# A change to a kernel

A Trainium2 kernel in raw Bass. Each change is traced through the code before it is run; then its result is given, and at the end why.

## The inputs

From the reference program:

~~~python
D_MODEL = 1024
BATCH = 1
SEQ = 512
DEPTH = 2
CTX_LEN = 256
GRID_W = 64
HEAD_DIM = 64
ROPE_BASE = 10000.0
EPS = 1e-6
NEG_INF = -1e30
GDN_HEADS = D_MODEL // 128
GDN_DIM = 64
GDN_CHUNK = 64
SHORT_CONV = 3
DIFF_HEADS = D_MODEL // 256
DIFF_DIM = 64
DIFF_VDIM = 2 * DIFF_DIM
Q_BLOCK = 128
SWA_HEADS = D_MODEL // 128
SWA_KV_HEADS = 2
SWA_GROUP = SWA_HEADS // SWA_KV_HEADS
SWA_WINDOW = 128
SWA_BLOCK = 128
HY_CH = D_MODEL // 2
HY_ORDER = 2
HY_BANDS = 16
HY_EMB = 1 + 2 * HY_BANDS
HY_HID = 64
HY_MIN_DECAY = math.log(1e-2) / 1.5
HY_MAX_DECAY = math.log(1e-2) / 0.3
D_FF = ((8 * D_MODEL // 3 + 127) // 128) * 128
FFN_CONV = 3
N_MOD = 6
AB_SPLITS = (3 * GDN_HEADS * GDN_DIM, GDN_HEADS * GDN_DIM, 2 * GDN_HEADS, 2 * GDN_HEADS,
             DIFF_HEADS * 2 * DIFF_DIM, DIFF_HEADS * 2 * DIFF_DIM, DIFF_HEADS * DIFF_VDIM)
AB_OUT = GDN_HEADS * GDN_DIM + DIFF_HEADS * DIFF_VDIM
CD_OUT = SWA_HEADS * HEAD_DIM + HY_CH
~~~

The reference program's inputs, by name, type and shape:

~~~text
x: float32 [1, 512, 1024]
c: float32 [1, 1024]
ctx: float32 [1, 256, 1024]
c_ctx: float32 [1024]
w_mod: float32 [2, 1024, 6144]
b_mod: float32 [2, 6144]
norm_g: float32 [2, 4, 1024]
ffn_w_up: float32 [2, 1024, 5632]
ffn_conv: float32 [2, 3, 5632]
ffn_w_down: float32 [2, 2816, 1024]
ab_w_in: float32 [1, 1024, 3616]
ab_w_out: float32 [1, 1024, 1024]
gdn_conv: float32 [1, 3, 1536]
gdn_a_log: float32 [1, 2, 8]
gdn_dt_bias: float32 [1, 2, 8]
gdn_norm_g: float32 [1, 64]
diff_lambda: float32 [1, 4, 64]
diff_norm_g: float32 [1, 128]
cd_w_in: float32 [1, 1024, 2304]
cd_w_out: float32 [1, 1024, 1024]
swa_sink: float32 [1, 8]
hy_conv: float32 [1, 3, 1536]
hy_w1: float32 [1, 33, 64]
hy_b1: float32 [1, 64]
hy_w2: float32 [1, 64, 64]
hy_b2: float32 [1, 64]
hy_w3: float32 [1, 64, 2048]
hy_freq: float32 [1, 2, 64]
hy_bias: float32 [1, 2, 512]
~~~

## The kernel

This version passes the check below. Parts that the changes do not touch are left out, as marked.

~~~python
import math
from contextlib import ExitStack
import numpy as np
import concourse.bass as bass
from concourse import mybir
F32 = mybir.dt.float32
ALU = mybir.AluOpType
ACT = mybir.ActivationFunctionType
AX = mybir.AxisListType
D = 1024
KT = D // 128
N_X, N_Z = 512, 256
N_ALL = N_X + N_Z
TX, TZ = N_X // 128, N_Z // 128
TT = TX + TZ
D_FF = 2816
FT = D_FF // 128
EPS = 1e-6
HEAD = 64
# ... lines 20 to 42 left out
    def put(name, a, rows=128):
# ... lines 44 to 46 left out
    rot = np.zeros((128, 128))
# ... lines 48 to 64 left out
    both = lambda a: np.tile(a, (2, 1))
# ... lines 66 to 95 left out
    lo, hi = math.log(1e-2) / 1.5, math.log(1e-2) / 0.3
# ... lines 97 to 102 left out
class Core:
    def __init__(self, nc, a, ctx):
        self.nc, self.a, self.ctx = nc, a, ctx
        self.at = 0
        self.mem = ctx.enter_context(nc.sbuf_tensor("mem", [128, 53200], F32))
        self.ps = ctx.enter_context(nc.psum_tensor("banks", [128, 8, 512], F32))
        self.table, self.tab = self.room(TABLE_COLS), {}
# ... lines 110 to 113 left out
        self.rows = self.mem[:, self.at - TT * D:self.at]
# ... lines 115 to 119 left out
        self.gates = self.room(4 * D).rearrange("p (v u d) -> p v u d", v=2, u=2)
        self.ht = self.room(KT * N_ALL)
# ... lines 122 to 125 left out
        self.loads, self.range_of, self.issued, self.used = [], {}, 0, {}
# ... lines 127 to 134 left out
    def plan(self, name, views):
        self.range_of[name] = (len(self.loads), len(self.loads) + len(views))
        self.loads += views
# ... lines 138 to 141 left out
        lo, hi = self.range_of[stage]
# ... lines 143 to 159 left out
        lo = self.range_of[stage][0]
# ... lines 161 to 164 left out
    def arrived(self, pe, n):
        pe.wait_ge(self.slot_in[n % RING], 16 * (n // RING + 1))
def chain(eng, sem):
    count = [0]
    def link(ins):
        count[0] += 1
        ins.then_inc(sem, 1)
        eng.wait_ge(sem, count[0])
    return link
def stage(c):
    c.stage_n += 1
    c.used = {}
# ... lines 177 to 181 left out
    def sem(name):
        c.spent.append(c.nc.alloc_semaphore(f"{name}_{n}"))
        return c.spent[-1]
# ... lines 185 to 192 left out
def hy_tap(c, t, tile):
    return c.cols[:, 1, 88 + 12 * t + tile:89 + 12 * t + tile]
# ... lines 195 to 199 left out
class Modulation:
    LOADS = 6 * 4
    def __init__(self, c, l):
        self.c, self.l = c, l
        o = c.arena_size - 3072
        self.mod, self.bias = c.arena[:, o:o + 1536], c.arena[:, o + 1536:o + 3072]
        self.gain = c.small[:, 0:512]
        self.weights = c.arena[:, o - 2048:o].rearrange("p (k n) -> p k n", k=2)
# ... lines 208 to 246 left out
def ht_view(c):
    return c.ht.rearrange("p (k t) -> p k t", k=KT)
def token_tile(c, t):
    return c.x[:, t, :] if t < TX else c.z[:, t - TX, :]
def plan_all(c):
    a = c.a
    ktiles = lambda w: w.rearrange("(k p) n -> p k n", p=128)
    chunks = lambda w, n=256: [ktiles(w)[:, :, i:i + n] for i in range(0, w.shape[1], n)]
    down = lambda w: [ktiles(w)[:, h * 11:(h + 1) * 11, i:i + 128] for i in range(0, D, 128) for h in range(2)]
    by_pairs = lambda w, parts: [ktiles(w)[:, 11 * h + lo:11 * h + hi, i:i + 256]
                                 for i in range(0, D, 256) for lo, hi in parts for h in range(2)]
    def up(w):
        both = chunks(w, 128)
        return [both[i] for n in range(FT) for i in (n, FT + n)]
    mods = lambda w: [ktiles(w)[:, k:k + 2, i * D:(i + 1) * D] for i in range(6) for k in range(0, KT, 2)]
    ab, cd = a["ab_w_in"][0], a["cd_w_in"][0]
    c.plan("mod0", mods(a["w_mod"][0])[0:8])
    c.plan("diff_qk", chunks(ab[:, 2080:3104]))
    c.plan("diff_v", chunks(ab[:, 3104:3616]))
    c.plan("gdn_qkv", chunks(ab[:, 0:1536], 128))
    c.plan("gdn_gate", chunks(ab[:, 1536:2048], 128))
    c.plan("ab_out", chunks(a["ab_w_out"][0]))
# ... lines 269 to 276 stand in the diff
    c.plan("up1", up(a["ffn_w_up"][1]))
    c.plan("down1", by_pairs(a["ffn_w_down"][1], DownPairs.PARTS) * 2)
def convolve(c, link, y, px, pz, z, tap):
    v = c.nc.vector
# ... lines 281 to 295 left out
def diff_attention(c):
    nc = c.nc
    st, sem = stage(c)
# ... lines 299 to 303 left out
    raw = out[:, 0:4, :]
# ... lines 305 to 311 left out
    n_units = len(units)
    place = lambda u: units[u][1] * TT + units[u][0]
    scale = HEAD ** -0.5
# ... lines 315 to 318 left out
    turn = flat[:, 3072:3072 + N_ALL]
# ... lines 320 to 322 left out
    with st, nc.Block() as block:
# ... lines 324 to 326 left out
        dve_chain, bank_shared, turned_x = sem("dve_chain"), sem("bank_shared"), sem("turned_x")
# ... lines 328 to 389 left out
        def _(act):
# ... lines 391 to 404 left out
            def keep(u):
                act.wait_ge(valued, u + 1)
                nc.scalar.activation(by_unit[:, place(u), :], valued_at, ACT.Copy,
                                     scale=inverse[:, u % 4, 0:1]).then_inc(kept, 1)
# ... lines 409 to 486 left out
    st, sem = stage(c)
# ... lines 488 to 490 left out
    n_pairs, n_conv, n_norm = 8, 6, 4
    lo = c.range_of["gdn_qkv"][0]
    assert c.range_of["gdn_gate"][0] == lo + 2 * n_conv
    fast = FastPairs(c, lo, N_ALL, (c.arena[:, 0:1536], c.arena[:, 1536:3072], c.arena[:, o:o + 1536]), tuple(range(6)))
    sums = c.ps[:, 6:8, :].rearrange("p b n -> p (b n)")
    def raw(i, part):
        n = 2 * i + part + (2 if i < n_conv else 0)
        return qkv[:, n, :] if n < 2 * n_conv else gate[:, n - 2 * n_conv + (2 if i < n_conv else 0), :]
# ... lines 499 to 555 left out
            def middle(i, part):
                n = 2 * i + part
                act.wait_ge(whole, 7 * i + 6 + part)
                if i:
                    act.wait_ge(convolved, n - 1)
                f(qkv[:, n, :], raw(i, part), ACT.Identity, scale=gdn_tap(c, 1, n)).then_inc(drained, 1)
# ... lines 562 to 602 left out
            def join_tokens():
                v.tensor_tensor(fast.t1, fast.b12, fast.b11, ALU.subtract).then_inc(tokens_joined, 1)
                dve.wait_ge(tokens_joined, 1)
                v.tensor_tensor(fast.t2, fast.b22, fast.t1, ALU.subtract).then_inc(tokens_joined, 1)
# ... lines 607 to 624 left out
            def add_up(i, to, one, name):
                dve.wait_ge(strassen, 7 * i + fast.ORDER.index(name) + 1)
                v.tensor_tensor(to, one, fast.out(i, name), ALU.add).then_inc(whole, 1)
# ... lines 628 to 672 left out
    st, sem = stage(c)
# ... lines 674 to 676 left out
    bank = lambda g, what: c.ps[:, 4 * (g % 2) + what, :]
# ... lines 678 to 738 left out
        self.kd, self.Y, self.S, self.T, self.X, self.D = (take(2) for _ in range(6))
# ... lines 740 to 742 left out
def delta_rule(c):
    nc = c.nc
    st, sem = stage(c)
# ... lines 746 to 748 left out
    half = lambda ap, r: ap[:, 256 * r:256 * r + 256]
# ... lines 750 to 752 left out
    rows = lambda name, s: small(c, name)[:, 8 * s:8 * s + 8].unsqueeze(2).to_broadcast([128, 8, 64])
# ... lines 754 to 763 left out
    GR, LEVEL, REC, OUT = 0, (1, 2), (3, 4), 5
    blocks = [(p, pa, slice(64 * p, 64 * p + 64)) for p in range(4) for pa in halves]
    both = [(pa, slice(64 * n, 64 * n + 64)) for n in range(8) for pa in halves]
# ... lines 767 to 1048 left out
            def turn(s, n):
                dve.wait_ge(level_sb[s % 2], DVE_STEPS * (s // 2) + 5 + 3 * n)
                v.transpose(m.X[s % 2], m.D[s % 2]).then_inc(level_sb[s % 2], 1)
# ... lines 1052 to 1134 left out
    st, sem = stage(c)
# ... lines 1136 to 1181 left out
def mix_and_up_programs(c, l, z, name, src, sem):
# ... lines 1183 to 1187 left out
    unit_banks, turn_banks = ((0, 1, 2, 3), ((4, 5), (6, 7))) if z else ((0, 2, 4, 6), ((1, 3), (5, 7)))
    out_lo, up_lo = c.range_of[name][0], c.range_of[f"up{l}"][0]
    ht = ht_view(c)
    hidden, o = ffn_hidden(c)
    n_all = N_X + z
# ... lines 1193 to 1198 left out
    early, late = ((0, N_X), (N_X, N_ALL)) if z else ((0, 256), (256, N_X))
    begun = 1 if z else 2
    fast = UpPairs(c, up_lo, begun, n_all, hidden, c.arena[:, o:c.arena_size])
    product, act_out, dve_out, squared = (sem(n) for n in ("product", "act_out", "dve_out", "squared"))
    summed, rooted, scaled_branch, added = (sem(n) for n in ("summed", "rooted", "scaled_branch", "added"))
    norm_rooted, scaled, turned, act_norm, dve_norm = (sem(n) for n in ("norm_rooted", "scaled", "turned",
                                                                      "act_norm", "dve_norm"))
    act_chain, up_product, drained, convolved, gated, done, dve_chain = \
        (sem(n) for n in ("act_chain", "up_product", "drained", "convolved", "gated", "done", "dve_chain"))
    strassen, copied, whole, weights_joined, tokens_joined, hidden_joined = \
        (sem(n) for n in ("strassen", "copied", "whole", "weights_joined", "tokens_joined", "hidden_joined"))
# ... lines 1210 to 1294 left out
        square_link, link = chain(act, squared), chain(act, act_chain)
# ... lines 1296 to 1335 left out
        def middle(n, half):
            act.wait_ge(whole, 7 * (n - begun) + 6 + half)
            if half:
                act.wait_ge(done, n)
            elif n > begun:
                act.wait_ge(convolved, 2 * (n - 1) + 1)
            dst = gbuf if half else hidden[:, n, :]
            f(dst[:, 0:n_all], fast.raw(n, half), ACT.Identity, scale=middle_tap(n, half)).then_inc(drained, 1)
# ... lines 1344 to 1366 left out
    def vector(dve, between):
        v = nc.vector
        link = chain(dve, dve_chain)
# ... lines 1370 to 1388 left out
        def scale(i):
            dve.wait_ge(norm_rooted, i + 1)
            link(v.reciprocal(norm_rstd[:, i:i + 1], norm_rstd[:, i:i + 1]))
            v.tensor_scalar(y[:, i % 4, :], token_tile(c, i), norm_rstd[:, i:i + 1], None, ALU.mult).then_inc(scaled, 1)
# ... lines 1393 to 1415 left out
        def multiply(n):
            dve.wait_ge(gated, n + 1)
            v.tensor_tensor(hidden[:, n, 0:n_all], hidden[:, n, 0:n_all], gbuf[:, 0:n_all], ALU.mult).then_inc(done, 1)
        def join_tokens():
            dve.wait_ge(act_norm, len(tiles))
            dve.wait_ge(dve_norm, len(tiles))
            v.tensor_tensor(fast.t1, fast.b12, fast.b11, ALU.subtract).then_inc(tokens_joined, 1)
            dve.wait_ge(tokens_joined, 1)
            v.tensor_tensor(fast.t2, fast.b22, fast.t1, ALU.subtract).then_inc(tokens_joined, 1)
            dve.wait_ge(tokens_joined, 2)
            v.tensor_tensor(fast.t4, fast.b21, fast.t2, ALU.subtract).then_inc(tokens_joined, 1)
# ... lines 1427 to 1429 left out
        def join_weights(n):
            i = n - begun
            s1, s2, s4 = fast.sums(n)
# ... lines 1433 to 1442 left out
        def add_up(i, to, one, name):
            dve.wait_ge(strassen, 7 * i + fast.ORDER.index(name) + 1)
            v.tensor_tensor(to, one, fast.out(i, name), ALU.add).then_inc(whole, 1)
        def convolve_pair(n, half):
            dve.wait_ge(drained, per * 2 * begun + 2 * (n - begun) + half + 1)
            raw = fast.raw(n, half)
            convolve(c, link, gbuf if half else hidden[:, n, :], raw, raw[:, N_X:n_all], z,
                     lambda t: ffn_tap(c, l, t, n + half * FT)).then_inc(convolved, 1)
        def join_hidden(n):
            k = n - FT // 2
            if z == 0 and k >= 0:
                (a11, a21), (a12, a22) = (DownPairs.tokens(c, row) for row in (k, n))
                s1, s2, s4 = DownPairs.sums(c, k)
                dve.wait_ge(done, n + 1)
                v.tensor_tensor(s1, a21, a22, ALU.add).then_inc(hidden_joined, 1)
                dve.wait_ge(hidden_joined, 4 * k + 1)
                v.tensor_tensor(s2, s1, a11, ALU.subtract).then_inc(hidden_joined, 1)
                v.tensor_tensor(a21, a11, a21, ALU.subtract).then_inc(hidden_joined, 1)
                dve.wait_ge(hidden_joined, 4 * k + 2)
                v.tensor_tensor(s4, a12, s2, ALU.subtract).then_inc(hidden_joined, 1)
        join_tokens()
        for n in range(begun):
# ... lines 1465 to 1467 left out
            for half in range(2):
                dve.wait_ge(drained, per * (2 * n + half + 1))
                bank = 4 * (n % 2) + 2 * half
                convolve(c, link, gbuf if half else hidden[:, n, :], c.ps[:, bank, :], c.ps[:, bank + 1, :], z,
                         lambda t: ffn_tap(c, l, t, n + half * FT)).then_inc(convolved, 1)
                if half == 0 and n:
                    multiply(n - 1)
        for n in range(begun, FT):
# ... lines 1476 to 1482 left out
            dve.wait_ge(copied, i + 1)
# ... lines 1484 to 1486 left out
            dve.wait_ge(whole, 7 * i + 1)
            add_up(i, value_rows[0], gate_rows[1], "p7")
            dve.wait_ge(whole, 7 * i + 3)
            add_up(i, value_rows[1], value_rows[0], "p5")
            add_up(i, gate_rows[1], gate_rows[1], "p5")
            dve.wait_ge(whole, 7 * i + 5)
# ... lines 1493 to 1500 left out
    def gathered(pe):
        pe.wait_ge(whole, 7 * (FT - begun))
    def complete(pe):
        pe.wait_ge(done, FT)
# ... lines 1505 to 1508 left out
    st, sem = stage(c)
# ... lines 1510 to 1519 left out
            scalar(act)
        @block.vector
        def _(dve):
            vector(dve, lambda: None)
# ... lines 1524 to 1533 stand in the diff
        self.t3 = self.b12
    def out(self, i, name):
        q = (7 * i + self.ORDER.index(name)) % len(self.bank_order)
        return self.c.ps[:, self.bank_order[q], 0:self.half]
    def weights(self, n, half):
        return self.c.slot(self.lo + 2 * n + half, KT, 128)
# ... lines 1540 to 1545 stand in the diff
                           (4, 5, 6, 7, 0, 1, 2, 3) if begun == 1 else (1, 3, 5, 7, 0, 2, 4, 6))
        self.n_all, self.hidden = n_all, hidden
        self.value = room[:, 0:2 * N_ALL].rearrange("p (b t) -> p b t", b=2)
    def raw(self, n, half):
        if half:
            return self.value[:, n % 2, 0:self.n_all]
        return self.hidden[:, n + 1, 0:self.n_all] if n + 1 < FT else self.c.small[:, 0:self.n_all]
def ffn_hidden(c):
    return c.arena[:, 0:FT * N_ALL].rearrange("p (k t) -> p k t", k=FT), FT * N_ALL
class Spread:
    def __init__(self, c, l, sem):
        self.c, self.l, self.m = c, l, Modulation(c, l)
        self.turned, self.columns, self.gate_rows, self.gate, self.gates_dve, self.gates_act = (
            sem(n) for n in ("columns_turned", "columns", "gate_rows", "gate", "gates_dve", "gates_act"))
# ... lines 1560 to 1590 left out
    def turn_gate(self, pe, n, w, r, banks):
# ... lines 1592 to 1594 left out
        else:
            pe.wait_ge(self.gates_dve, n)
            pe.wait_ge(self.gates_act, n)
# ... lines 1598 to 1602 left out
    def keep_gate_dve(self, dve, n, w, r, banks):
        c = self.c
        dve.wait_ge(self.gate, n + 1)
        for g in range(2):
            last = c.nc.vector.tensor_copy(c.gates[:, w, r, 256 * g:256 * g + 256], c.ps[:, banks[g], 0:256])
        last.then_inc(self.gates_dve, 1)
    def keep_gate_act(self, act, n, w, r, banks):
        c = self.c
        act.wait_ge(self.gate, n + 1)
        for g in range(2, 4):
            last = c.nc.scalar.activation(c.gates[:, w, r, 256 * g:256 * g + 256], c.ps[:, banks[g], 0:256], ACT.Copy)
        last.then_inc(self.gates_act, 1)
class RowChain:
    def __init__(self, c, sem, n_chunks, ht=None, y=None):
        self.c, self.ht = c, ht
# ... lines 1618 to 1628 left out
    def branch_root(self, act, i):
        act.wait_ge(self.summed, i + 1)
        self.c.nc.scalar.activation(self.rstd[:, i:i + 1], self.rstd[:, i:i + 1], ACT.Sqrt, bias=EPS,
                                    scale=1.0 / D).then_inc(self.rooted, 1)
# ... lines 1633 to 1642 left out
    def norm_root(self, act, i, ready=None):
# ... lines 1644 to 1648 left out
        c.nc.scalar.activation(self.norm_rstd[:, i:i + 1], norm_squares(c)[:, i:i + 1], ACT.Sqrt, bias=EPS,
                               scale=1.0 / D).then_inc(self.norm_rooted, 1)
    def scale(self, dve, i):
        v = self.c.nc.vector
        dve.wait_ge(self.norm_rooted, i + 1)
        v.reciprocal(self.norm_rstd[:, i:i + 1], self.norm_rstd[:, i:i + 1]).then_inc(self.norm_inverted, 1)
        dve.wait_ge(self.norm_inverted, i + 1)
        v.tensor_scalar(self.y[:, i, :], token_tile(self.c, i), self.norm_rstd[:, i:i + 1], None,
                        ALU.mult).then_inc(self.scaled, 1)
    def turn(self, pe, i, banks, depth=1):
# ... lines 1659 to 1667 left out
    def modulate_act(self, act, i, banks):
        c = self.c
        act.wait_ge(self.turned, i + 1)
        r = int(i >= TX)
        for k in range(4):
            last = c.nc.scalar.activation(self.ht[:, k, i * 128:(i + 1) * 128], c.ps[:, banks[0], k * 128:(k + 1) * 128],
                                          ACT.Identity, scale=c.coef[:, 0, 0, r, k:k + 1], bias=c.coef[:, 0, 1, r, k:k + 1])
        last.then_inc(self.act_norm, 1)
    def modulate_dve(self, dve, i, banks):
        c = self.c
        dve.wait_ge(self.turned, i + 1)
        r = int(i >= TX)
        for k in range(4, KT):
            last = c.nc.vector.tensor_scalar(self.ht[:, k, i * 128:(i + 1) * 128],
                                             c.ps[:, banks[1], (k - 4) * 128:(k - 3) * 128],
                                             c.coef[:, 0, 0, r, k:k + 1], c.coef[:, 0, 1, r, k:k + 1], ALU.mult, ALU.add)
        last.then_inc(self.dve_norm, 1)
class Down:
    CHUNKS, BANKS = 8, 4
    def __init__(self, c, sem, rows, side, pairs):
        self.c, self.rows, self.side, self.pairs = c, rows, side, pairs
        self.lo = c.range_of["down0"][0]
        self.units = [(j, t) for j in range(self.CHUNKS) for t in range(TX, TT)]
        self.product, self.act_out, self.dve_out = sem("down_product"), sem("down_act_out"), sem("down_dve_out")
        for n, (j, t) in enumerate(self.units):
            for h in range(2):
                c.used[self.lo + 2 * j + h] = (self.product, n + 1)
# ... lines 1695 to 1727 left out
class DownPairs:
    PARTS = ((0, 6), (6, 11))
    ORDER = ("p1", "p2", "p6", "p5", "p7", "p3", "p4")
    FREED = {"p6": 1, "p2": 2, "p7": 3, "p5": 5, "p3": 6, "p4": 7}
    STEPS, PER_GROUP, LOADS = 8, 4, "down1"
    def __init__(self, c, sem, rows):
        self.c, self.rows, self.n_parts = c, rows, len(self.PARTS)
        self.lo = c.range_of[self.LOADS][0]
        names = ("pairs_product", "pairs_copied", "pairs_whole", "pairs_joined")
        self.product, self.copied, self.whole, self.joined = (sem(n) for n in names)
# ... lines 1738 to 1747 left out
    def sums(c, k):
        hidden = ffn_hidden(c)[0]
        z = c.z.rearrange("p t d -> p (t d)")
        o = _TABLE["cos"][0] + 256 * (k - 8)
        last = z[:, 256 * k:256 * k + 256] if k < 8 else c.table[:, o:o + 256]
        return [ap.rearrange("p (g t) -> p g t", g=2) for ap in (hidden[:, k, N_X:N_ALL], hidden[:, FT // 2 + k, N_X:N_ALL], last)]
# ... lines 1754 to 1758 left out
        lo, hi = self.PARTS[q % self.n_parts]
        n = hi - lo
        (b11, b12), (b21, b22) = ([self.c.slot(self.lo + 2 * q + h, n, 256)[:, :, at:at + 128] for at in (0, 128)] for h in range(2))
        t1, t2, t4 = (ap[:, 0:128 * n].rearrange("p (k n) -> p k n", k=n) for ap in self.weight_sums(q))
# ... lines 1763 to 1771 left out
        b11, b12, b21, b22, t1, t2, t4 = self.parts(q)
# ... lines 1773 to 1780 left out
    def out(self, name):
        return self.c.ps[:, self.ORDER.index(name), 0:128]
    def step(self, pe, s, complete=None):
        c, group = self.c, s // self.PER_GROUP
        for part in range(self.n_parts):
# ... lines 1786 to 1815 left out
        at = 256 * (s % self.PER_GROUP) + 128 * j
# ... lines 1817 to 1824 left out
        def add_up(to, one, name):
            dve.wait_ge(*self.done(s, name))
            self.c.nc.vector.tensor_tensor(to, one, self.out(name), ALU.add).then_inc(self.whole, 1)
# ... lines 1828 to 1846 left out
class FirstDownPairs(DownPairs):
    PARTS = ((0, 4), (4, 8), (8, 11))
    LOADS = "down0x"
    def __init__(self, c, sem, rows, side):
# ... lines 1851 to 1855 left out
        late, gate, spare = c.ht[:, 4 * D:6 * D], c.gates[:, 0].rearrange("p u d -> p (u d)"), c.arena[:, FT * N_ALL:]
        whole = lambda ap: [ap[:, 128 * lo:128 * hi] for lo, hi in self.PARTS]
# ... lines 1858 to 1861 left out
    def part_rows(self, b, h, group, part):
        lo, hi = self.PARTS[part]
        at = 256 * group + 128 * b
        return self.hidden[:, 11 * h + lo:11 * h + hi, at:at + 128]
    def part_sums(self, i, group, part):
        lo, hi = self.PARTS[part]
# ... lines 1868 to 1870 left out
    def row(self, b, k, group):
        return self.hidden[:, k, 256 * group + 128 * b:256 * group + 128 * b + 128]
    def row_sum(self, i, k, group):
        part = k // 4
        return self.part_sums(i, group, part)[:, k - self.PARTS[part][0], :]
    def join_rows(self, dve, group, part):
# ... lines 1877 to 1879 left out
        s1, s2, s4 = (self.part_sums(i, group, part) for i in range(3))
# ... lines 1881 to 1901 left out
    def load_side(self, pool):
        weights = self.c.a["w_mod"][self.side.l].rearrange("(k p) n -> p k n", p=128)
# ... lines 1904 to 1913 left out
class Features:
    def __init__(self, c, name, n_tiles, dst, kind, sem, banks, z=0, taps=None, cols=256, work=None, turn_banks=(6, 7)):
        self.c, self.name, self.n_tiles, self.dst, self.kind, self.z, self.taps = c, name, n_tiles, dst, kind, z, taps
        self.turn_banks = turn_banks
        self.lo, self.per, self.banks, self.cols = c.range_of[name][0], cols // 128, banks, cols
        self.per_tile = 2 if z else 1
        names = ("product", "drained", "done", "rotated", "chain")
        self.product, self.drained, self.done, self.rotated, self.dve_chain = (sem(f"{name}_{n}") for n in names)
# ... lines 1922 to 1928 left out
    def rotate(self, pe, n):
        c = self.c
        pe.wait_ge(self.drained, self.per_tile * n + 1)
        behind = len(set(self.turn_banks))
        if n >= behind:
            pe.wait_ge(self.done, n - behind + 1)
        c.nc.tensor.matmul(c.ps[:, self.turn_banks[n % 2], :], c.tab["rot"], self.raw[:, n % 2, :],
                           start=True, stop=True).then_inc(self.rotated, 1)
    def tensor(self, pe, ht, between=None):
        c, slots = self.c, len(self.banks)
        for n in range(self.n_tiles):
            if n >= slots:
                pe.wait_ge(self.drained, self.per_tile * (n - slots + 1))
                if self.kind == "conv":
                    pe.wait_ge(self.done, n - slots + 1)
# ... lines 1944 to 1959 left out
    def scalar(self, act, between=None):
        c = self.c
        f = c.nc.scalar.activation
        for n in range(self.n_tiles):
            act.wait_ge(self.product, n + 1)
            px, pz = c.ps[:, self.bank(n)[0], :], c.ps[:, self.bank(n)[-1], 0:self.z]
            if self.kind == "rope":
                if n >= 2:
                    act.wait_ge(self.done, n - 1)
                f(self.raw[:, n % 2, :], px, ACT.Copy).then_inc(self.drained, 1)
                if self.z:
                    f(self.dst[:, n, N_X:N_X + self.z], pz, ACT.Copy).then_inc(self.drained, 1)
            else:
                f(self.dst[:, n, 0:N_X], px, ACT.Identity, scale=self.taps(1, n)).then_inc(self.drained, 1)
            if between:
                between(act, n)
    def vector(self, dve, between=None):
        c = self.c
        v = c.nc.vector
        link = chain(dve, self.dve_chain)
        for n in range(self.n_tiles):
            dve.wait_ge(self.drained, self.per_tile * n + 1)
            if self.kind == "rope":
                v.tensor_tensor(self.turned_cos[:, n % 2, :], self.raw[:, n % 2, :], c.tab["cos"], ALU.mult)
                dve.wait_ge(self.rotated, n + 1)
                link(v.tensor_tensor(self.turned_sin[:, n % 2, :], c.ps[:, self.turn_banks[n % 2], :], c.tab["sin"], ALU.mult))
                v.tensor_tensor(self.dst[:, n, 0:N_X], self.turned_cos[:, n % 2, :], self.turned_sin[:, n % 2, :],
                                ALU.add).then_inc(self.done, 1)
            else:
                convolve(c, link, self.dst[:, n, :], c.ps[:, self.bank(n)[0], :], None, 0,
                         lambda t: self.taps(t, n)).then_inc(self.done, 1)
            if between:
                between(dve, n)
def down_and_project(c):
    nc, a = c.nc, c.a
    st, sem = stage(c)
    ht = c.arena[:, 0:KT * N_ALL].rearrange("p (k t) -> p k t", k=KT)
    _, q, k_, _, v_, _, _, u, work = cd_buffers(c)
    rows = RowChain(c, sem, Down.CHUNKS, ht)
# ... lines 1999 to 2006 stand in the diff
    n_units, image_squares = len(down.units), Down.CHUNKS * TX
    side_banks, turn_banks, late_banks = (2, 3, 4, 5), (4, 5), (1, 3)
    gate_banks = (1, 2, 3, 6)
    with st, nc.Block() as block:
        v_product, v_act, v_dve = sem("v_product"), sem("v_act"), sem("v_dve")
        c.used[v_lo] = (v_product, TT)
        @block.sync
        def _(sp):
            for name in ("down0x", "down0", "swa_q", "hy_in", "swa_k", "swa_v"):
                c.stream(sp, name, 0 if name == "swa_v" else RING)
        @block.gpsimd
        def _(pool):
            net.load(pool)
            pairs.load_side(pool)
        @block.tensor
        def _(pe):
# ... lines 2023 to 2025 left out
            pe.wait_ge(pairs.copied, pairs.STEPS)
            pe.wait_ge(pairs.whole, 7 * pairs.STEPS)
            pe.wait_ge(pairs.mod_drained, 2)
            spread.turn_columns(0, side_banks)
            pe.wait_ge(spread.columns, 4)
            for n in range(n_units):
# ... lines 2032 to 2068 stand in the diff
                if t >= 4:
                    pe.wait_ge(v_dve if t % 2 else v_act, (t - 4) // 2 + 1)
                for k in range(KT):
                    last = nc.tensor.matmul(c.ps[:, bank, 0:128], ht[:, k, t * 128:(t + 1) * 128], w[:, k, :],
                                            start=k == 0, stop=k == KT - 1)
                last.then_inc(v_product, 1)
        @block.scalar
        def _(act):
            spread.m.load_biases(act, pairs.rows_in)
            spread.m.load_gains(act, pairs.rows_in)
# ... lines 2079 to 2086 left out
            for q in range(n_units):
# ... lines 2088 to 2092 left out
                    for i in range(2 * (q - 3), 2 * (q - 3) + 2):
                        rows.norm_root(act, i)
                if 5 <= q < 5 + TX:
                    rows.modulate_act(act, q - 5, turn_banks)
            down.square(act, n_units - 1)
# ... lines 2098 to 2117 stand in the diff
                nc.scalar.activation(v_[:, t, :], c.ps[:, (0, 2, 4, 5)[t % 4], 0:128], ACT.Copy).then_inc(v_act, 1)
        @block.vector
        def _(dve):
            dve.wait_ge(c.tables_back, 32)
            parts = pairs.n_parts
# ... lines 2123 to 2138 left out
            for q in range(n_units):
                if q == 0:
                    spread.keep_columns(dve, 0, side_banks)
                    for i in range(TX):
                        rows.sum_squares(dve, i, image_squares)
                if q in (2, 3):
                    for i in range(2 * (q - 2), 2 * (q - 2) + 2):
                        rows.add(dve, i)
                if q in (4, 5):
                    for i in range(2 * (q - 4), 2 * (q - 4) + 2):
# ... lines 2149 to 2179 stand in the diff
                nc.vector.tensor_copy(v_[:, t, :], c.ps[:, (0, 2, 4, 5)[t % 4], 0:128]).then_inc(v_dve, 1)
def up_down_and_store(c):
    nc = c.nc
    st, sem = stage(c)
    rows = RowChain(c, sem, Down.CHUNKS)
    down = DownPairs(c, sem, rows)
    up_sync, up_tensor, up_scalar, up_vector, gathered, complete = mix_and_up_programs(c, 1, 0, "cd_out", cd_buffers(c)[0],
                                                                                         lambda name: sem(f"up_{name}"))
    half, steps = down.PER_GROUP, down.STEPS
# ... lines 2189 to 2231 left out
class GdnGates:
    def __init__(self, c, sem, at, groups):
        self.c, self.groups = c, groups
        self.raw = at[:, 0:192].rearrange("p (s v) -> p s v", v=8)
        self.rates = at[:, 192:208].rearrange("p (v s) -> p v s", v=2)
        self.by_head = at[:, 208:240].rearrange("p (i s) -> p i s", i=2)
        self.weights = at[:, 240:496].rearrange("p (k n) -> p k n", k=KT)
        names = ("gates_in", "gates_product", "gates_kept", "gates_picked", "gates_sums", "act_step", "dve_step", "rates_in")
        self.came, self.product, self.kept, self.picked, self.sums, self.act_step, self.dve_step, self.rates_in = (
            sem(n) for n in names)
        self.n_dve, self.n_act = 0, 0
    def load(self, eng):
        a = self.c.a
        w = a["ab_w_in"][0][:, 2048:2080].rearrange("(k p) n -> p k n", p=128)
        eng.dma_start(self.weights, w).then_inc(self.came, 16)
# ... lines 2247 to 2262 left out
    def multiply(self, pe, ht, banks):
        c = self.c
        pe.wait_ge(self.came, self.LOADED)
        for bank, tokens in zip(banks, (slice(0, N_X), slice(N_X, N_ALL))):
# ... lines 2267 to 2288 left out
    def spread(self, eng, bank):
# ... lines 2290 to 2302 left out
        self.dve(eng, v.tensor_scalar(self.small("work"), alpha, -1.0, None, ALU.mult))
        self.dve(eng, v.tensor_tensor(self.small("work"), self.small("work"), alpha, ALU.min))
# ... lines 2305 to 2349 left out
    def __init__(self, c, sem):
        self.c = c
        self.rows = c.small[:, 768:1024].rearrange("p (u d) -> p u d", u=4)
        self.prod = c.small[:, 1024:1152].rearrange("p (u d) -> p u d", u=2)
        self.dots = c.stat[:, 200:202]
        self.came, self.step, self.exped = sem("lambda_in"), sem("lambda_step"), sem("lambda_exped")
# ... lines 2356 to 2377 left out
    st, sem = stage(c)
    ht = ht_view(c)
# ... lines 2380 to 2382 left out
    taps = [a["ffn_conv"][l].rearrange("t (u c) -> t u c", c=128) for l in range(2)]
# ... lines 2384 to 2392 left out
    rows = RowChain(c, sem, 1, ht, y)
# ... lines 2394 to 2514 left out
            def others(act, n):
                if n == 0:
                    gates.keep(act, (7, 5))
                if n == 2:
                    gates.soften(act)
                    lam.exp(act)
                if n == 7:
                    gates.exps(act)
# ... lines 2523 to 2636 left out
    def __init__(self, c, hy, sem, bank):
        self.c, self.hy, self.bank = c, hy, bank
        self.came, self.product, self.chained, self.sined = (sem(n) for n in ("net_in", "net_product", "net_chained", "sined"))
# ... lines 2640 to 2659 left out
        def link(ins):
            done[0] += 1
            ins.then_inc(self.chained, 1)
            dve.wait_ge(self.chained, done[0])
# ... lines 2664 to 2671 left out
    def sine(self, act, i):
        h = (self.hy.h1, self.hy.h2)[i]
        act.wait_ge(self.chained, 6 * (i + 1))
        self.c.nc.scalar.activation(h, h, ACT.Sin).then_inc(self.sined, 1)
class Filters:
    STEPS = 16
    def __init__(self, c, hy, sem, banks):
        self.c, self.hy, self.banks = c, hy, banks
        names = ("filter_tables", "sides_joined", "filter_product", "even_kept", "lags_ready", "lags_squared", "lags_added",
                 "unfolded", "norm_product", "norm_done", "norm_chain")
        (self.came, self.joined, self.product, self.even_kept, self.ready, self.squared, self.added, self.unfolded,
         self.norm_product, self.norm_done, self.norm_chain) = (sem(n) for n in names)
# ... lines 2684 to 3152 left out
~~~

## The check

Each version is built for the chip and then run in the instruction-level simulator with its race detector on. The run must end, and the outputs must be finite and agree with the reference within bounds. A version can fail by a data race, a semaphore race, a deadlock, NaN or inf, wrong values, a read of memory that it has not written, or a refusal by the build. The simulator fills memory that was never written with NaN and refuses most reads of bytes that still belong to an earlier tile.

## Change 1, to the kernel above

~~~diff
--- before.py
+++ after.py
@@ -269,8 +269,8 @@
     c.plan("up0", up(a["ffn_w_up"][0]))
     c.plan("down0x", by_pairs(a["ffn_w_down"][0], FirstDownPairs.PARTS) * 2)
     c.plan("down0", down(a["ffn_w_down"][0]))
-    c.plan("swa_q", chunks(cd[:, 0:512]))
-    c.plan("hy_in", chunks(cd[:, 768:2304]))
+    c.plan("swa_q", chunks(cd[:, 0:512], 128))
+    c.plan("hy_in", chunks(cd[:, 768:2304], 128))
     c.plan("swa_k", chunks(cd[:, 512:640], 128))
     c.plan("swa_v", chunks(cd[:, 640:768], 128))
     c.plan("cd_out", chunks(a["cd_w_out"][0]))
@@ -1524,10 +1524,10 @@
 class FastPairs:
     ORDER = ("p1", "p2", "p6", "p5", "p7", "p3", "p4")
     FREED = {"p6": 1, "p2": 2, "p7": 3, "p5": 5, "p3": 6, "p4": 7}
-    def __init__(self, c, lo, n_all, sums_of_tokens, bank_order):
+    def __init__(self, c, lo, n_all, sums_of_tokens, bank_order, ht=None):
         self.c, self.lo, self.bank_order = c, lo, bank_order
         self.half = h = n_all // 2
-        ht = ht_view(c)
+        ht = ht_view(c) if ht is None else ht
         self.b11, self.b12 = ht[:, 0:4, 0:h], ht[:, 0:4, h:n_all]
         self.b21, self.b22 = ht[:, 4:8, 0:h], ht[:, 4:8, h:n_all]
         self.t1, self.t2, self.t4 = (ap[:, 0:4 * h].rearrange("p (k t) -> p k t", k=4) for ap in sums_of_tokens)
@@ -1540,6 +1540,144 @@
     def sums(self, n):
         slots = [(self.lo + 2 * n + half) % RING * SLOT + 1024 for half in range(2)]
         return [self.c.ring[:, at:at + 512].rearrange("p (k n) -> p k n", k=4) for at in (slots[0], slots[0] + 512, slots[1])]
+class PairFeatures(FastPairs):
+    def __init__(self, c, sem, lo, n_pairs, n_rope, ht, n_all, token_sums, places, dst, raw, work, turn_banks, taps=None):
+        FastPairs.__init__(self, c, lo, n_all, (token_sums[0], token_sums[1], token_sums[3]), places, ht)
+        self.t3 = token_sums[2][:, 0:4 * self.half].rearrange("p (k t) -> p k t", k=4)
+        self.n_pairs, self.n_rope, self.n_all, self.dst, self.raw, self.taps = n_pairs, n_rope, n_all, dst, raw, taps
+        self.turn_banks = turn_banks
+        self.turned_cos, self.turned_sin = (work[:, 1024 * i:1024 * i + 1024].rearrange("p (b t) -> p b t", b=2) for i in range(2))
+        names = ("features_strassen", "features_copied", "features_whole", "features_weights", "features_tokens", "features_drained",
+                 "features_convolved", "features_rotated", "features_done", "features_chain")
+        (self.strassen, self.copied, self.whole, self.weights_joined, self.tokens_joined, self.drained, self.convolved,
+         self.rotated, self.done, self.dve_chain) = (sem(n) for n in names)
+        for n in range(2 * n_pairs):
+            c.used[lo + n] = (self.strassen, 7 * (n // 2) + 7)
+    def out(self, i, name):
+        bank, at = self.bank_order[(7 * i + self.ORDER.index(name)) % len(self.bank_order)]
+        return self.c.ps[:, bank, at:at + self.half]
+    def times(self, pe, i, name, weights, tokens):
+        q = 7 * i + self.ORDER.index(name) - len(self.bank_order)
+        if q >= 0:
+            owner, of = self.ORDER[q % 7], q // 7
+            if owner == "p1":
+                pe.wait_ge(self.copied, of + 1)
+            else:
+                pe.wait_ge(self.whole, 7 * of + self.FREED[owner])
+        for k in range(4):
+            last = self.c.nc.tensor.matmul(self.out(i, name), weights[:, k, :], tokens[:, k, :], start=k == 0, stop=k == 3)
+        last.then_inc(self.strassen, 1)
+    def rotate(self, pe, n):
+        pe.wait_ge(self.whole, 7 * (n // 2) + 6 + n % 2)
+        behind = len(set(self.turn_banks))
+        if n >= behind:
+            pe.wait_ge(self.done, n - behind + 1)
+        self.c.nc.tensor.matmul(self.c.ps[:, self.turn_banks[n % 2], :], self.c.tab["rot"], self.dst(n)[:, 0:N_X],
+                                start=True, stop=True).then_inc(self.rotated, 1)
+    def tensor(self, pe, between):
+        for i in range(self.n_pairs):
+            w1, w2 = self.weights(i, 0), self.weights(i, 1)
+            s1, s2, s4 = self.sums(i)
+            for part in range(2):
+                self.c.arrived(pe, self.lo + 2 * i + part)
+            self.times(pe, i, "p1", w1[:, 0:4], self.b11)
+            self.times(pe, i, "p2", w1[:, 4:8], self.b21)
+            pe.wait_ge(self.tokens_joined, 2)
+            pe.wait_ge(self.weights_joined, 4 * i + 2)
+            self.times(pe, i, "p6", s2, self.t2)
+            self.times(pe, i, "p5", s1, self.t1)
+            if 0 < i <= self.n_rope:
+                self.rotate(pe, 2 * i - 2)
+            between(pe, i, 0)
+            pe.wait_ge(self.tokens_joined, 4)
+            pe.wait_ge(self.weights_joined, 4 * i + 4)
+            self.times(pe, i, "p7", w2[:, 0:4], self.t3)
+            self.times(pe, i, "p3", s4, self.b22)
+            self.times(pe, i, "p4", w2[:, 4:8], self.t4)
+            if 0 < i <= self.n_rope:
+                self.rotate(pe, 2 * i - 1)
+            between(pe, i, 1)
+        if self.n_rope == self.n_pairs:
+            for n in (2 * self.n_pairs - 2, 2 * self.n_pairs - 1):
+                self.rotate(pe, n)
+    def middle(self, act, n):
+        i = self.n_rope + n // 2
+        act.wait_ge(self.whole, 7 * i + 6 + n % 2)
+        if n >= 2:
+            act.wait_ge(self.convolved, n - 1)
+        self.c.nc.scalar.activation(self.dst(2 * i + n % 2), self.raw(2 * i + n % 2), ACT.Identity,
+                                    scale=self.taps(1, n)).then_inc(self.drained, 1)
+    def scalar(self, act, between):
+        for i in range(self.n_pairs + 1):
+            if i > self.n_rope:
+                for part in range(2):
+                    self.middle(act, 2 * (i - 1 - self.n_rope) + part)
+            if i < self.n_pairs:
+                act.wait_ge(self.strassen, 7 * i + 1)
+                self.c.nc.scalar.activation(self.raw(2 * i)[:, 0:self.half], self.out(i, "p1"), ACT.Copy).then_inc(self.copied, 1)
+                between(act, i)
+    def join_tokens(self, dve, n):
+        v = self.c.nc.vector
+        if n:
+            dve.wait_ge(self.tokens_joined, n if n < 3 else 2)
+        to, one, other = ((self.t1, self.b12, self.b11), (self.t2, self.b22, self.t1), (self.t3, self.b22, self.b12),
+                          (self.t4, self.b21, self.t2))[n]
+        v.tensor_tensor(to, one, other, ALU.subtract).then_inc(self.tokens_joined, 1)
+    def join_weights(self, dve, i):
+        v = self.c.nc.vector
+        w1, w2 = self.weights(i, 0), self.weights(i, 1)
+        s1, s2, s4 = self.sums(i)
+        for part in range(2):
+            self.c.arrived(dve, self.lo + 2 * i + part)
+        v.tensor_tensor(s1, w2[:, 0:4], w2[:, 4:8], ALU.add).then_inc(self.weights_joined, 1)
+        dve.wait_ge(self.weights_joined, 4 * i + 1)
+        v.tensor_tensor(s2, s1, w1[:, 0:4], ALU.subtract).then_inc(self.weights_joined, 1)
+        v.tensor_tensor(w2[:, 0:4], w1[:, 0:4], w2[:, 0:4], ALU.subtract).then_inc(self.weights_joined, 1)
+        dve.wait_ge(self.weights_joined, 4 * i + 2)
+        v.tensor_tensor(s4, w1[:, 4:8], s2, ALU.subtract).then_inc(self.weights_joined, 1)
+    def add_up(self, dve, i):
+        h = self.half
+        (x11, x12), (x21, x22) = ([self.raw(2 * i + part)[:, at:at + h] for at in (0, h)] for part in range(2))
+        def add(to, one, name):
+            dve.wait_ge(self.strassen, 7 * i + self.ORDER.index(name) + 1)
+            self.c.nc.vector.tensor_tensor(to, one, self.out(i, name), ALU.add).then_inc(self.whole, 1)
+        dve.wait_ge(self.copied, i + 1)
+        add(x12, x11, "p6")
+        add(x11, x11, "p2")
+        dve.wait_ge(self.whole, 7 * i + 1)
+        add(x21, x12, "p7")
+        dve.wait_ge(self.whole, 7 * i + 3)
+        add(x22, x21, "p5")
+        add(x12, x12, "p5")
+        dve.wait_ge(self.whole, 7 * i + 5)
+        add(x12, x12, "p3")
+        add(x21, x21, "p4")
+    def turn_rows(self, dve, link, n):
+        c, v = self.c, self.c.nc.vector
+        dve.wait_ge(self.whole, 7 * (n // 2) + 6 + n % 2)
+        v.tensor_tensor(self.turned_cos[:, n % 2, :], self.dst(n)[:, 0:N_X], c.tab["cos"], ALU.mult)
+        dve.wait_ge(self.rotated, n + 1)
+        link(v.tensor_tensor(self.turned_sin[:, n % 2, :], c.ps[:, self.turn_banks[n % 2], :], c.tab["sin"], ALU.mult))
+        v.tensor_tensor(self.dst(n)[:, 0:N_X], self.turned_cos[:, n % 2, :], self.turned_sin[:, n % 2, :],
+                        ALU.add).then_inc(self.done, 1)
+    def convolve_row(self, dve, link, n):
+        i = self.n_rope + n // 2
+        dve.wait_ge(self.drained, n + 1)
+        convolve(self.c, link, self.dst(2 * i + n % 2), self.raw(2 * i + n % 2), None, 0,
+                 lambda t: self.taps(t, n)).then_inc(self.convolved, 1)
+    def vector(self, dve, between):
+        link = chain(dve, self.dve_chain)
+        for i in range(self.n_pairs + 1):
+            if i + 1 < self.n_pairs:
+                self.join_weights(dve, i + 1)
+            for n in (2 * i - 2, 2 * i - 1):
+                if 0 <= n < 2 * self.n_rope:
+                    self.turn_rows(dve, link, n)
+                elif n >= 2 * self.n_rope:
+                    self.convolve_row(dve, link, n - 2 * self.n_rope)
+            if i < self.n_pairs:
+                self.add_up(dve, i)
+                between(dve, i)
 class UpPairs(FastPairs):
     def __init__(self, c, lo, begun, n_all, hidden, room):
         FastPairs.__init__(self, c, lo, n_all, (room[:, 2 * N_ALL:], c.gates[:, 0].rearrange("p u d -> p (u d)"), room[:, 4 * N_ALL:]),
@@ -1999,8 +2137,14 @@
     spread = Spread(c, 1, sem)
     pairs = FirstDownPairs(c, sem, rows, spread.m)
     down = Down(c, sem, rows, spread.m, pairs)
-    swa_q = Features(c, "swa_q", 4, q, "rope", sem, [(4,), (5,), (0,)], work=work)
-    hy_in = Features(c, "hy_in", 12, u, "conv", sem, [(5,), (0,), (4,)], taps=lambda t, n: hy_tap(c, t, n))
+    n_pairs, n_rope = 8, 2
+    last_raw = c.ht[:, 4 * D:5 * D].rearrange("p (b t) -> p b t", b=2)
+    row = lambda n: q[:, n, :] if n < 4 else u[:, n - 4, :]
+    raw = lambda n: q[:, n, :] if n < 4 else u[:, n - 2, :] if n < 14 else last_raw[:, n - 14, :]
+    assert c.range_of["hy_in"][0] == c.range_of["swa_q"][0] + 4
+    fast = PairFeatures(c, sem, c.range_of["swa_q"][0], n_pairs, n_rope, ht, N_X, [c.ht[:, i * D:(i + 1) * D] for i in range(4)],
+                        [(b, at) for b in (4, 5, 0) for at in (0, 256)], row, raw, work[:, 1024:3072], (6, 7),
+                        lambda t, n: hy_tap(c, t, n))
     swa_k = Features(c, "swa_k", 1, k_, "rope", sem, [(1, 3)], z=N_Z, cols=128, work=work)
     net = FilterFeatures(c, Hyena(c), sem, 7)
     v_lo = c.range_of["swa_v"][0]
@@ -2032,37 +2176,36 @@
                 down.unit(pe, n)
                 if 5 <= n < 5 + TX:
                     rows.turn(pe, n - 5, turn_banks)
-            def context_turns(pe, n):
-                if n == 1:
+            def others(pe, i, late):
+                if (i, late) == (0, 1):
                     pe.wait_ge(down.dve_out, n_units // 2)
-                if n in (1, 2):
-                    rows.turn(pe, TX + n - 1, late_banks)
-            def gates(pe, n):
-                if n == 1:
+                    pe.wait_ge(down.act_out, n_units // 2)
+                    rows.turn(pe, TX, late_banks)
                     pe.wait_ge(pairs.mod_drained, 6)
-                    pe.wait_ge(swa_q.done, 4)
+                if (i, late) == (1, 0):
+                    rows.turn(pe, TX + 1, late_banks)
+                if (i, late) == (3, 0):
+                    pe.wait_ge(fast.done, 2 * n_rope)
+                    pe.wait_ge(rows.act_norm, TT)
+                    pe.wait_ge(rows.dve_norm, TT)
                     spread.turn_columns(1, gate_banks)
-                if n == 2:
+                if (i, late) in ((3, 1), (5, 0)):
+                    net.multiply(pe, (i - 3) // 2)
+                if (i, late) == (4, 1):
                     pe.wait_ge(spread.columns, 9)
-                if n in (2, 3):
-                    spread.turn_gate(pe, n - 2, n - 2, 0, gate_banks)
-                if n in (5, 8):
-                    net.multiply(pe, (n - 5) // 3)
+                    spread.turn_gate(pe, 0, 0, 0, gate_banks)
+                if (i, late) == (5, 1):
+                    spread.turn_gate(pe, 1, 1, 0, gate_banks)
             pe.wait_ge(rows.act_norm, TX)
             pe.wait_ge(rows.dve_norm, TX)
             pe.wait_ge(down.act_out, n_units // 2 - 1)
-            swa_q.tensor(pe, ht, context_turns)
-            pe.wait_ge(swa_q.drained, 3)
-            pe.wait_ge(rows.act_norm, TT)
-            pe.wait_ge(rows.dve_norm, TT)
-            pe.wait_ge(down.act_out, n_units // 2)
-            hy_in.tensor(pe, ht, gates)
+            fast.tensor(pe, others)
             pe.wait_ge(spread.gates_dve, 2)
             pe.wait_ge(spread.gates_act, 2)
-            pe.wait_ge(swa_q.done, 4)
             swa_k.tensor(pe, ht)
             c.arrived(pe, v_lo)
-            pe.wait_ge(hy_in.done, 12)
+            pe.wait_ge(fast.copied, n_pairs)
+            pe.wait_ge(fast.whole, 7 * n_pairs)
             w = c.slot(v_lo, KT, 128)
             for t in range(TT):
                 bank = (0, 2, 4, 5)[t % 4]
@@ -2098,20 +2241,18 @@
             for i in range(TX, TT):
                 rows.branch_root(act, i)
             rows.norm_root(act, TX)
-            def context(act, n):
-                if n == 0:
+            def others(act, i):
+                if i == 0:
                     rows.norm_root(act, TX + 1)
-                if n in (1, 2):
-                    rows.modulate_act(act, TX + n - 1, late_banks)
-            def gates(act, n):
-                if n in (2, 3):
+                    rows.modulate_act(act, TX, late_banks)
+                if i == 1:
+                    rows.modulate_act(act, TX + 1, late_banks)
+                if i in (4, 6):
+                    net.sine(act, (i - 4) // 2)
+                if i in (4, 5):
                     act.wait_ge(rows.added, TT)
-                    spread.keep_gate_act(act, n - 2, n - 2, 0, gate_banks)
-                if n in (6, 9):
-                    net.sine(act, (n - 6) // 3)
-            swa_q.scalar(act, context)
-            hy_in.scalar(act, gates)
-            act.wait_ge(swa_q.done, 4)
+                    spread.keep_gate_act(act, i - 4, i - 4, 0, gate_banks)
+            fast.scalar(act, others)
             swa_k.scalar(act)
             for t in range(0, TT, 2):
                 act.wait_ge(v_product, t + 1)
@@ -2149,31 +2290,37 @@
                         rows.scale(dve, i)
                 if 5 <= q < 5 + TX:
                     rows.modulate_dve(dve, q - 5, turn_banks)
+                if q == 10:
+                    dve.wait_ge(rows.act_norm, TX)
+                    dve.wait_ge(rows.dve_norm, TX)
+                if q >= 10 and q % 2 == 0:
+                    fast.join_tokens(dve, (q - 10) // 2)
                 if q % 2:
                     down.keep_dve(dve, q)
+            fast.join_tokens(dve, 3)
+            fast.join_weights(dve, 0)
             for i in range(TX, TT):
                 rows.sum_squares(dve, i, image_squares + n_units)
             for i in range(TX, TT):
                 rows.add(dve, i)
-            def context(dve, n):
-                if n == 0:
-                    for i in range(TX, TT):
-                        rows.scale(dve, i)
-                if n in (1, 2):
-                    rows.modulate_dve(dve, TX + n - 1, late_banks)
-            def gates(dve, n):
-                if n == 0:
+            for i in range(TX, TT):
+                rows.scale(dve, i)
+            def others(dve, i):
+                if i == 0:
+                    rows.modulate_dve(dve, TX, late_banks)
+                if i == 1:
+                    rows.modulate_dve(dve, TX + 1, late_banks)
+                if i == 2:
                     dve.wait_ge(pairs.mod_drained, 6)
                     spread.weight_gates(dve)
-                if n == 1:
+                if i == 3:
                     spread.keep_columns(dve, 1, gate_banks)
-                if n in (2, 3):
+                if i in (4, 5):
                     dve.wait_ge(rows.added, TT)
-                    spread.keep_gate_dve(dve, n - 2, n - 2, 0, gate_banks)
-                if n in (5, 8):
-                    net.reduce(dve, (n - 5) // 3)
-            swa_q.vector(dve, context)
-            hy_in.vector(dve, gates)
+                    spread.keep_gate_dve(dve, i - 4, i - 4, 0, gate_banks)
+                if i in (3, 5):
+                    net.reduce(dve, (i - 3) // 2)
+            fast.vector(dve, others)
             swa_k.vector(dve)
             for t in range(1, TT, 2):
                 dve.wait_ge(v_product, t + 1)
~~~

### Trace

1. Hunks in order.
 - `plan_all`: `swa_q` becomes 4 loads of 128 columns and `hy_in` becomes 12.
 - `FastPairs.__init__`: optional `ht`.
 - New `PairFeatures`: seven products per pair, ten semaphores, ring slots, PSUM places, `turn_banks`.
 - `down_and_project` setup: 8 pairs, 2 of them rope. Token sums go to `c.ht[:, 0:4D]`, `last_raw` to `c.ht[:, 4D:5D]`. Places are banks 4, 5, 0 at columns 0 and 256.
 - PE: `others` replaces `context_turns` and `gates`, and tail waits change.
 - ACT and DVE: the same regrouping, with token joins inside the down loop.

2. Loads. `cd[:, 0:512]` gives 4 chunks and `cd[:, 768:2304]` gives 12, so 16 loads make 8 pairs. The assert wants hy_in at swa_q + 4, which holds. `c.used[lo + n]` is strassen `7*(n//2)+7`: loads 0,1 at 7, loads 14,15 at 56. PE issues 56 products. Each weight view is 8 x 128 = 1024 columns, and `sums` starts at +1024 as before. This closes.

3. Is the arithmetic right? s1=A21+A22, s2=s1-A11, w2[0:4]=A11-A21, s4=A12-s2. t1=B12-B11, t2=B22-t1, t3=B22-B12, t4=B21-t2. Then x12=p1+p6, x11=p1+p2, x21=x12+p7, x22=x21+p5, x12+=p5, x12+=p3, x21+=p4. This is Winograd's scheme with the sign of t4 absorbed. Part 0 is whole at 7i+6 and part 1 at 7i+7, which is what `rotate`, `middle` and `turn_rows` wait for.

4. Same-engine reads on DVE. The second join waits `tokens_joined` 1, the third and fourth wait 2. In `join_weights`, s1 is awaited at 4i+1 and s2 at 4i+2. Writing w2[0:4] follows the wait for the s1 instruction that read it; PE uses it only after 4i+4. In `add_up`, x12 is awaited at 7i+1, x21 at 7i+3, the next x12 at 7i+5. `turned_cos` precedes the linked `turned_sin` on the FIFO queue. These close.

5. Reuse of the six places, by value. q = 7i + index - 6. In pair 0 only p4 has q=0: owner p1, `copied` 1. In pair 1, p1 has q=1, owner p2, `whole` 2; p2 has owner p6, `whole` 1; p3 has q=6, owner p4, `whole` 7; p4 waits `copied` 2. In pair 7, p1 has q=43, owner p2 of pair 6, `whole` 44. Overwriting the same columns is therefore ordered.

6. Ordering within a bank is another matter, since a place is only half of one. Pair 0 puts p1 at bank 4 columns 0:256, p2 at bank 4 columns 256:512, p6 and p5 in bank 5, p7 and p3 in bank 0. ACT waits `strassen, 7 * i + 1` and then reads `self.out(i, "p1")`, bank 4. PE, after p1's `then_inc(self.strassen, 1)`, issues p2 into bank 4; for i=0 its q is -5, so `times` waits on nothing. Does any line keep p2 away from the copy? `copied` is awaited only by p4. Nothing does.

7. The same pattern occurs on DVE. It reads p6 from bank 5 after strassen 3, while PE may write p5 into bank 5 with no wait on that read. In pair 1, p1 goes to place 7 % 6 = 1 (bank 4, high) while p4 of pair 0 sits at place 0 (bank 4, low). PE's wait is `whole` 2, whereas DVE reads p4 at add 7. That is another unordered pair. In the middle pair 3, p1 has q 21, place 3 (bank 5, high); its neighbour at place 2 is p4 of pair 2 (q 20), read by add 7 of that pair, while PE waits only for add 2.

8. Do disjoint columns excuse this? The Trainium skill's PSUM page says that two engines in one bank and quadrant at once raise a collision even at disjoint columns, and that the hardware does not arbitrate. All 128 partitions are used on both sides, so every quadrant is shared. Its rule is to guard by bank and quadrant, not by address. The finding is a TensorE write against a ScalarE or VectorE read of one bank, unordered. The printed passing code gives each product its own bank: `DownPairs.out` spends a bank on 128 columns.

9. `has_written` bits: does p2's `start=True` harm p1? It clears bank 4's bits, but p1's four matmuls are complete in queue order and nothing adds to them afterwards. Values stand.

10. Deadlock, pair 0. DVE's `rows.scale(TX+1)` needs ACT's `norm_root(TX+1)`, in `others(0)` after strassen 1. PE's p1 needs `act_norm` 4, `dve_norm` 4, `act_out` 7 and loads, all from earlier work. `weights_joined` 2 precedes the scales. PE's turn of tile 4 comes after p4, which needs only `copied` 1; DVE and ACT then modulate it.
 - Pair 1: PE turns tile 5 after p5 and `rotate(0)`. DVE's `turn_rows(1)` needs `rotated` 2, after p4 of pair 1, whose `copied` 2 ACT provides.
 - Pair 3: `fast.done` 4 came in DVE's loop 2. `drained` 1 and 2 come from ACT's middles at its i=3. Gates at 4 and 5 match on all engines. The last trip, i=8, runs middles 10, 11 and conv rows 10, 11. No cycle appears among printed lines.

11. Buffers. Raw row n is u[n-2], so dst(6)=u[2]=raw(4); `middle(2)` waits `convolved` 1, and `middle(3)` waits 2. dst(14)=u[10]=raw(12): `middle(10)` waits `convolved` 9. `last_raw` is first written in pair 7, long after ACT waited for the context turns. The token sums start at q=10 behind `act_norm` and `dve_norm` 4. The definitions of `RowChain.y`, `cd_buffers` and Down's banks are left out; no fault is shown there.

12. Tail. swa_k writes banks 1 and 3 after `gates_dve` and `gates_act` 2; its rotation in bank 6 follows too. The v products use 0, 2, 4, 5 after `copied` 8 and `whole` 56, which order those banks.

13. Weighing: arithmetic, counts and liveness hold on the printed lines. The open fault is step 6, met at pair 0 as soon as p1 completes: ACT reads bank 4 while PE writes its other half. A detector that works by bank should report it first; one that compares only columns would let the version through. The forecast is a bank conflict.

Verdict before the run: it fails with a data race (chance of passing: 38 in 100).

### Result

The version failed with a data race.

~~~text
PsumBankConflict: PSUM bank conflict (core 0): Activation READ(banks) and the earlier PE WRITE(banks) both use PSUM bank 4, partitions 0-31, and nothing orders them: the earlier instruction is PE instruction #6279 and engine Activation is only synchronized with PE instructions through #6275.
Prior Instruction I-12373 :  PE Matmult out=[dt.float32@banks_set+2304:[[4096, 128], [1, 256]]] in=[dt.float32@mem_set+35713:[[53200, 128], [1, 256]], dt.float32@mem_set+25969:[[53200, 128], [1, 128]]] start_tensor_calc=False stop_tensor_calc=True tile_size=(128, 128) tile_position=(0, 0)  update:S[features_strassen_8]++1
Current Instruction I-13084 : ACT Activation wait:S[features_strassen_8]>=1 out=[dt.float32@mem_set+36481:[[53200, 128], [1, 256]]] in=[dt.float32@banks_set+2048:[[4096, 128], [1, 256]], 0, 1, 0] func=ActivationFunctionType.Copy  update:S[features_copied_8]++1
~~~

## Trying a fix

Step 6 found this: PE instruction #6279 is `p2`, ending at 2304 in bank 4; the Activation is the `p1` copy, ordered only through #6275. One product per bank cures it and step 7's pairs; `rotate(2 * i - 1)` must then precede `p4`, which newly waits for `add_up(i)`.

~~~diff
--- before.py
+++ after.py
@@ -1589,4 +1589,5 @@
             if 0 < i <= self.n_rope:
                 self.rotate(pe, 2 * i - 2)
+                self.rotate(pe, 2 * i - 1)
             between(pe, i, 0)
             pe.wait_ge(self.tokens_joined, 4)
@@ -1595,6 +1596,4 @@
             self.times(pe, i, "p3", s4, self.b22)
             self.times(pe, i, "p4", w2[:, 4:8], self.t4)
-            if 0 < i <= self.n_rope:
-                self.rotate(pe, 2 * i - 1)
             between(pe, i, 1)
         if self.n_rope == self.n_pairs:
@@ -2144,5 +2143,5 @@
     assert c.range_of["hy_in"][0] == c.range_of["swa_q"][0] + 4
     fast = PairFeatures(c, sem, c.range_of["swa_q"][0], n_pairs, n_rope, ht, N_X, [c.ht[:, i * D:(i + 1) * D] for i in range(4)],
-                        [(b, at) for b in (4, 5, 0) for at in (0, 256)], row, raw, work[:, 1024:3072], (6, 7),
+                        [(b, 0) for b in (4, 5, 0)], row, raw, work[:, 1024:3072], (6, 7),
                         lambda t, n: hy_tap(c, t, n))
     swa_k = Features(c, "swa_k", 1, k_, "rope", sem, [(1, 3)], z=N_Z, cols=128, work=work)
~~~

With three places, p5 waits for the copy of p1, p7 for add 2, p3 for add 1, p4 for add 5, and the next pair's p1, p2, p6 for adds 3, 6, 7. Both rotations come before those DVE-dependent waits, so `turn_rows` cannot block `add_up`. The weight join ahead of `add_up` still needs a ring of at least four slots. That unprinted size, and buffers whose definitions are left out, are the main remaining risks. Chance of passing: 66 in 100.

The patched version passed the check.

The run confirms one product per bank with the earlier rotation, together; it was not run on a chip. The patch cures the fault but gives up run-ahead: `p7` now waits for add 2. The cause's "ending at 2304" is false: the output starts there. To put the rotation before `p4` alone would not be enough: `p7` and `p3` also newly wait for adds of `add_up(i)`, so with DVE's order unchanged the rotation has to precede `p7`. Whether the ring has the four slots that the try asks for rests on left-out lines.

## Why change 1 failed

The deciding rule is stated by the message and by the Trainium skill's PSUM page: two engines must be ordered by bank and quadrant, even where their columns are disjoint. Before the change, `Features` gave each tile whole banks, and PE waited for `drained` and, for convolutions, `done` before it reused one.

A chip would be harmed when the accesses overlap: the page reports error status 1004 and wrong data for colliding reads at disjoint columns.

The trace in hindsight. Step 6 decided it; step 8 supplied the rule.

Step 6: "`copied` is awaited only by p4" holds only among the products: DVE's `add_up` and the PE tail await it too, though neither wait keeps p2 from the copy.

Step 7: "p1 has q 21" is false by step 5's definition: q is 21 - 6 = 15, and 21 is the product number. In the same way "q 20" for p4 of pair 2 is a product number, and its q is 14. The places and the wait for add 2 are right.

Step 10: p4 "needs only `copied` 1" is false: it also stands behind `tokens_joined` 4 and `weights_joined` 4.

Step 12: "`copied` 8 and `whole` 56, which order those banks" holds for bank 2 too. That bank is not among the places; `gates_dve` 2 and `gates_act` 2 stand ahead of its reuse.

The result settles step 13's doubt whether the detector goes by bank. Step 7's further pairs were not reported; the patched version lacks them, each product in flight having a whole bank. Step 11 left hidden definitions open.

To carry over. When a change packs two products into one PSUM bank at different columns of the same quadrants, check for each product that the reader of its bank neighbour is ordered against the TensorE write, not only the previous user of the same columns.
